# A change to a kernel

A Trainium2 kernel in Tile. Each change is traced through the code before it is run; then its result is given, and at the end why.

## The inputs

From the reference program:

~~~python
D_MODEL = 1024
BATCH = 1
SEQ = 1024
DEPTH = 1
EPS = 1e-6
CHUNK = 128
GM_GROUPS = 8
GM_GROUP_DIM = 64
GM_WIDTH = GM_GROUPS * GM_GROUP_DIM
WINDOW = 128
Q_HEADS = 8
KV_HEADS = 2
Q_PER_KV = Q_HEADS // KV_HEADS
HEAD_DIM = 64
ATTN_WIDTH = Q_HEADS * HEAD_DIM
KV_WIDTH = KV_HEADS * HEAD_DIM
REL_BUCKETS = 32
REL_MAX_EXACT = REL_BUCKETS // 2
REL_MAX_DIST = 128
N_GROUPS_MOE = 4
EXPERTS_PER_GROUP = 4
N_EXPERTS = N_GROUPS_MOE * EXPERTS_PER_GROUP
TOP_K = 2
EXPERT_FF = 512
MASK_VALUE = -1e30
SPLIT_SIZES = (GM_WIDTH, GM_WIDTH, ATTN_WIDTH, KV_WIDTH, KV_WIDTH, D_MODEL, D_MODEL)
SPLIT_POINTS = tuple(int(v) for v in np.cumsum(SPLIT_SIZES)[:-1])
IN_WIDTH = int(sum(SPLIT_SIZES))
kernel_name = "hybrid_gmlp_swa_sink_hiermoe_block"
_drawn_inputs = setup_inputs
def setup_inputs(seed: int = 0) -> dict:
    key = jax.random.key(seed)
    ks = jax.random.split(key, 20)
    f32 = jnp.float32
    nrm = lambda k, shape, scale: jax.random.normal(k, shape, f32) * scale
    L = DEPTH
    return {
        "x": jax.random.normal(ks[0], (BATCH, SEQ, D_MODEL), f32),
        "attn_norm_g": 1.0 + nrm(ks[1], (L, D_MODEL), 0.02),
        "w_in": nrm(ks[2], (L, D_MODEL, IN_WIDTH), D_MODEL ** -0.5),
        "gm_v_norm_g": 1.0 + nrm(ks[3], (L, GM_WIDTH), 0.02),
        "gm_w_spatial": nrm(ks[4], (L, GM_GROUPS, CHUNK, CHUNK), CHUNK ** -0.5),
        "gm_b_spatial": 1.0 + nrm(ks[5], (L, GM_GROUPS, CHUNK), 0.02),
        "attn_sinks": nrm(ks[6], (L, Q_HEADS), 0.5),
        "rel_bias": nrm(ks[7], (REL_BUCKETS, Q_HEADS), 0.5),
        "w_proj_a": nrm(ks[8], (L, GM_WIDTH, D_MODEL), GM_WIDTH ** -0.5),
        "w_proj_b": nrm(ks[9], (L, ATTN_WIDTH, D_MODEL), ATTN_WIDTH ** -0.5),
        "w_out": nrm(ks[10], (L, D_MODEL, D_MODEL), D_MODEL ** -0.5),
        "ffn_norm_g": 1.0 + nrm(ks[11], (L, D_MODEL), 0.02),
        "router_group_w": nrm(ks[12], (L, D_MODEL, N_GROUPS_MOE), D_MODEL ** -0.5),
        "router_group_b": nrm(ks[13], (L, N_GROUPS_MOE), 0.01),
        "router_expert_w": nrm(ks[14], (L, N_GROUPS_MOE, D_MODEL, EXPERTS_PER_GROUP), D_MODEL ** -0.5),
        "router_expert_b": nrm(ks[15], (L, N_GROUPS_MOE, EXPERTS_PER_GROUP), 0.01),
        "expert_w_gate": nrm(ks[16], (L, N_EXPERTS, D_MODEL, EXPERT_FF), D_MODEL ** -0.5),
        "expert_w_up": nrm(ks[17], (L, N_EXPERTS, D_MODEL, EXPERT_FF), D_MODEL ** -0.5),
        "expert_w_down": nrm(ks[18], (L, N_EXPERTS, EXPERT_FF, D_MODEL), EXPERT_FF ** -0.5),
        "final_norm_g": 1.0 + nrm(ks[19], (D_MODEL,), 0.02),
    }
def setup_inputs(seed=0):
    import zlib
    import numpy as np
    out = dict(_drawn_inputs(seed))
    spreads = {}
    factors = {'attn_norm_g': 2.819,
     'gm_v_norm_g': 25.859,
     'gm_b_spatial': 14.624,
     'attn_sinks': 49.842,
     'router_group_b': 42.664,
     'router_expert_b': 64.0,
     'final_norm_g': 8.038,
     'ffn_norm_g': 8.0}
    for name, (base, spread) in spreads.items():
        noise = np.random.default_rng([zlib.crc32(name.encode()), seed]).standard_normal(out[name].shape)
        drawn = base * np.exp(spread * noise) if base else spread * noise
        out[name] = __import__('jax').numpy.asarray(drawn.astype(out[name].dtype))
    for name, factor in factors.items():
        out[name] = (out[name] * factor).astype(out[name].dtype)
    return out
~~~

## The kernel

This version passes the check below. Parts that the changes do not touch are left out, as marked.

~~~python
# ... lines 1 to 3 stand in the diff
import concourse.tile as tile
from concourse import mybir
from concourse._compat import with_exitstack
from concourse.masks import make_identity
F32 = mybir.dt.float32
F32R = mybir.dt.float32r
BF16 = mybir.dt.bfloat16
I32 = mybir.dt.int32
AF = mybir.ActivationFunctionType
ALU = mybir.AluOpType
AX = mybir.AxisListType
PSUM = bass.MemoryType.PSUM
DRAM = bass.MemoryType.DRAM
P = 128
H = P // 2
S = 1024
D = 1024
KT = D // P
NT = S // P
HT = 4
HS = HT * P
NH = 8
HD = 64
GM = 512
NG = 8
NE = 16
NGRP = 4
FF = 512
FK = FF // P
EPS = 1e-6
NEG = -1e30
CAP = S
XW = D + 8
# ... lines 37 to 58 stand in the diff
LOAD_AFTER = {
    **{g: (g + 9,) for g in range(4)}, 4: (15, 16), 5: (17, 18, 19), 6: (13,), 7: (), 8: (14,),
    **{g: (g + 11,) for g in range(9, 13)}, 13: (), 14: (),
}
RSQRT_SEED = float(0x5F3759DF) - 2.0**31 - 13 / 27 * 2.0**23
def dram_ap(ap, offset, dims):
    return bass.AP(tensor=ap.tensor, offset=ap.offset + offset, ap=dims)
@with_exitstack
def kernel_body(
    ctx: ExitStack,
    tc: tile.TileContext,
    x: bass.AP,
    attn_norm_g: bass.AP,
    w_in: bass.AP,
    gm_v_norm_g: bass.AP,
# ... lines 74 to 94 left out
):
# ... lines 96 to 107 left out
    h_d = dram.tile([S, D], F32, name="h_d")
    bias_1 = dram.tile([NH, 384], F32, name="bias_1")
    bias_d = dram.tile([NH, P, 384], F32, name="bias_d")
    const = ctx.enter_context(tc.tile_pool(name="const", bufs=1))
    small = ctx.enter_context(tc.tile_pool(name="small", bufs=2))
# ... lines 113 to 115 left out
    slots = ctx.enter_context(tc.tile_pool(name="slots", bufs=12))
    ps = ctx.enter_context(tc.tile_pool(name="ps", bufs=1, space=PSUM))
# ... lines 118 to 133 left out
        return slots.tile(shape, dt, tag="s8", name=name)
# ... lines 135 to 140 left out
    ident = const.tile([P, P], F32, name="ident")
    make_identity(nc, ident)
    def split_hi_lo(hi, lo, src, scale=None):
        if scale is None:
            nc.scalar.activation(hi, src, AF.Copy)
            return nc.vector.tensor_tensor(lo, src, hi, ALU.subtract)
        nc.scalar.activation(hi, src, AF.Copy, scale=scale)
        return nc.vector.scalar_tensor_tensor(lo, src, scale, hi, ALU.mult, ALU.subtract)
# ... lines 149 to 164 left out
    def keep_warm(bank, n):
        warm = bank("ps_warm")
        for _ in range(n):
            nc.tensor.transpose(warm[:, 0:P], ident, ident)
# ... lines 169 to 188 left out
    def first_row(p):
        if p == len(first_rows_of):
            first_rows_of.append(
                nc.values_load(
                    base_i[0:1, p : p + 1], engines=[mybir.EngineType.SP],
                    min_val=0, max_val=(NE - 1) * CAP,
# ... lines 195 to 197 left out
    class Granules:
# ... lines 199 to 201 left out
        def srcs(self, g):
            p, k = divmod(g, 12)
            if k < KT:
                rows = bass.ds(first_row(p) + k * P, P)
                return [(lambda r: r[:, 0:FF], wg[rows, :]), (lambda r: r[:, FF : 2 * FF], wu[rows, :])]
            return [(lambda r: r, wd[bass.ds(first_row(p) // 2 + (k - KT) * P, P), :])]
        def load(self, g):
# ... lines 209 to 217 left out
            elif at == "early":
                raw = early[0][:, 1, :]
# ... lines 220 to 234 left out
        def high(self, g):
            while len(self.split_tiles) <= g:
                self.take(len(self.split_tiles))
            scale = {"scale": g2T[:, g % 12 : g % 12 + 1]} if g % 12 < KT else {}
            nc.scalar.activation(self.split_tiles[g][:, 0, :], self.raw[g], AF.Copy, **scale)
# ... lines 240 to 247 left out
        def fill(self, g):
            self.high(g)
            self.low(g)
        def load_others(self, g):
            for more in LOAD_AFTER.get(g, (g + 9,)):
                self.load(more)
        def split(self, g):
            self.fill(g)
            self.load_others(g)
    granules = Granules()
    early = []
# ... lines 259 to 278 left out
    def setup_consts(nat):
        rows = (NGRP + 1) * KT
        pt = ps_tp("ps_const")
        for e in range(4):
            nc.tensor.transpose(
                pt[:, e * rows : (e + 1) * rows],
                nat[:, 0:512].rearrange("r (p e) -> r e p", e=4)[:, e, :], ident[0:rows, 0:rows],
            )
        turned = pt[:, 4 * rows : 4 * rows + KT + NG]
        nc.tensor.transpose(turned, nat[0 : KT + NG, 512:640], ident[0 : KT + NG, 0 : KT + NG])
        nc.vector.tensor_copy(g2T, turned[:, 0:KT])
        nc.vector.tensor_copy(bsT, turned[:, KT : KT + NG])
        by_e = pt[:, 0 : 4 * rows].rearrange("p (e x) -> p e x", x=rows)
# ... lines 292 to 314 left out
    ebase = misc[:, 16:32]
# ... lines 316 to 322 left out
    moe = None
    own = islot = cnt_i = dup_i = dup2_i = start_i = base_i = most_i = rank_at = None
    with ExitStack() as dctx:
# ... lines 326 to 350 left out
        def setup_ws(hf):
            wsT = slot8([P, 2, NG, P], F32R, f"wsT_{hf}")
            for hh in range(2):
# ... lines 354 to 362 left out
                for g in range(4):
                    nc.tensor.transpose(pt[:, g * P : (g + 1) * P], w[:, g, :], ident)
                sl = slice(4 * hh, 4 * hh + 4)
# ... lines 366 to 412 left out
        def normed_rows(hf):
# ... lines 414 to 421 left out
            def rstd_steps(i):
                n = n0 + i
                xns[i] = tmp4([P, D], F32, f"xn_{n}")
                ssq = small.tile([P, 1], F32, tag="ssq", name=f"n1_{n}_ssq")
                nc.scalar.activation(xns[i], xts[i], AF.Square, accum_out=ssq)
                ms = small.tile([P, 1], F32, tag="ms", name=f"n1_{n}_ms")
                yield nc.vector.tensor_scalar(ms, ssq, 1.0 / D, EPS, ALU.mult, ALU.add)
                rstds[i] = small.tile([P, 1], F32, tag="rstd", name=f"n1_{n}_rstd")
                yield from rsqrt_steps(rstds[i][:], ms[:], 1, f"n1_{n}")
            def scale(i, gB1):
                nc.vector.scalar_tensor_tensor(xns[i], xts[i], rstds[i], gB1, ALU.mult, ALU.mult)
            def transposed(i):
                for q in range(2):
                    pt = ps_tp(f"ps_x_{n0 + i}_{q}")
                    for k in range(4):
                        nc.tensor.transpose(
                            pt[:, k * P : (k + 1) * P], xns[i][:, (4 * q + k) * P : (4 * q + k + 1) * P], ident
                        )
                    sl = (slice(None), slice(None), slice(i * P, (i + 1) * P))
# ... lines 441 to 443 left out
            return xh, load, rstd_steps, scale, transposed
# ... lines 445 to 448 left out
        def gmlp_v(hf, xh, gmg):
            vln = [slot8([P, HT, GM], F32R, f"vln{i}_{hf}") for i in range(2)]
            accs, acts = {}, []
            def products(i, gs, j):
                t = slice(i * P, (i + 1) * P)
# ... lines 454 to 461 left out
            def normed(i):
# ... lines 463 to 473 left out
                split_hi_lo(vln[0][:, i, :], vln[1][:, i, :], gv, scale=rs[:, 0:1])
# ... lines 475 to 478 left out
        def first_input():
            with tc.manual_schedule(
                engines={
                    mybir.EngineType.SP, mybir.EngineType.Activation, mybir.EngineType.DVE,
                    mybir.EngineType.PE, mybir.EngineType.Pool,
                }
            ):
                keep_warm(ps_sc, WARM)
                xh, load, rstd_steps, scale, transposed = normed_rows(0)
# ... lines 488 to 493 left out
                scale(0, gB1)
# ... lines 495 to 502 left out
                scale(1, gB1)
# ... lines 504 to 511 left out
                scale(2, gB1)
# ... lines 513 to 516 left out
                for i in range(1, HT):
# ... lines 518 to 522 left out
                    if i == 1:
                        run(rstd_steps(3))
                        scale(3, gB1)
# ... lines 526 to 529 left out
        def second_input():
            xh, load, rstd_steps, scale, transposed = normed_rows(1)
            load(0)
            gB1 = load_gB(attn_norm_g[0], "gB1_1")
            for i in range(HT):
                run(rstd_steps(i))
                scale(i, gB1)
# ... lines 537 to 548 left out
        def half(hf, xh, vln, first):
            t0 = hf * HT
            halves = [slice(0, HD), slice(HD, P)]
            tiles = [slice(i * P, (i + 1) * P) for i in range(HT)]
# ... lines 553 to 557 left out
            raws, nat, of_bias = first or ({}, None, None)
            w = col_granule(f"k_{hf}", C_K, raws.get("k"))
# ... lines 560 to 571 left out
            w = col_granule(f"v_{hf}", C_VV, raws.get("v"))
# ... lines 573 to 576 left out
            def values():
                pt = ps_tp(f"ps_vt_{hf}")
                for i in range(HT):
                    nc.tensor.transpose(pt[:, i * P : (i + 1) * P], vT[:, i * P : (i + 1) * P], ident)
# ... lines 581 to 587 left out
            def queries(c, k):
                w, pc = gs[k // 2], slice(c * P, (c + 1) * P)
# ... lines 590 to 598 left out
            for c in range(4):
                for k in (KT - 2, KT - 1):
                    last = queries(c, k)
                for g in range(2):
                    lo = split_hi_lo(
                        qS[g][halves[g], c, :], qS[g][halves[1 - g], c, :], accs[c][halves[g]],
                        scale=HD ** -0.5,
# ... lines 606 to 613 left out
            for g2 in range(NG // 2):
                pp = ps_mm(f"ps_sv_{hf}_{g2}")
                for j in range(2):
                    g = 2 * g2 + j
                    dsl = slice(g * HD, (g + 1) * HD)
# ... lines 619 to 631 left out
            for i in range(HT):
# ... lines 633 to 641 left out
                for k in range(4):
                    nc.tensor.transpose(pt[:, k * P : (k + 1) * P], sv[:, i, k * P : (k + 1) * P], ident)
                sl = (slice(None), slice(None), tiles[i])
# ... lines 645 to 647 left out
            def attn_probs(i, g):
                n = t0 + i
# ... lines 650 to 656 left out
                for j in range(2):
# ... lines 658 to 662 left out
                    for c2 in range(2):
                        c = 2 * j + c2
                        h = 4 * g + c
                        nc.vector.tensor_tensor_reduce(
                            out=sc[:, c, 0:kw], in0=pp[:, c2 * 256 : c2 * 256 + kw],
                            in1=bias[:, h, b0 : b0 + kw], scale=-1.0, scalar=nsinks[:, h : h + 1],
                            op0=ALU.add, op1=ALU.min, accum_out=nm[:, c : c + 1],
                        )
                        nc.scalar.activation(
                            sc[:, c, 0:kw], sc[:, c, 0:kw], AF.Exp, bias=nm[:, c : c + 1], scale=-1.0,
# ... lines 673 to 685 left out
            def attn_values(i, g, sc):
                n = t0 + i
# ... lines 688 to 690 left out
                for kb in range(nk):
                    pt = ps_tp(f"ps_pt_{n}_{g}_{kb}")
                    for c in range(4):
                        nc.tensor.transpose(
                            pt[:, c * P : (c + 1) * P], sc[:, c, kb * P : (kb + 1) * P], ident
# ... lines 696 to 699 left out
                    for part in range(2):
                        nc.tensor.matmul(
                            pv, vt[:, vb, g, :], pT[:, part, :],
                            start=kb + part == 0, stop=kb == nk - 1 and part == 1,
# ... lines 704 to 709 left out
            def gate(br, j, c_gate):
# ... lines 711 to 714 left out
                return th, nc.scalar.activation(th, acc, AF.Tanh, scale=0.5)
            def proj(br, j, wp, srcT):
                acc = ps_mm(f"ps_p{br}{j}_{hf}")
                pc = slice((j % 2) * P, (j % 2 + 1) * P)
# ... lines 719 to 724 left out
            def wp_granule(br, j):
                cs = slice(j * P, (j + 2) * P)
# ... lines 727 to 753 left out
            for j in range(KT):
# ... lines 755 to 763 left out
                for i in range(HT):
                    split_hi_lo(ms[i][:, 0, j, :], ms[i][:, 1, j, :], dst[:, tiles[i]], scale=0.5)
            if hf == 1:
                nonlocal moe
                dctx.close()
                moe = ctx.enter_context(tc.tile_pool(name="moe", bufs=2))
# ... lines 770 to 772 left out
            for i in range(HT):
                nc.sync.dma_start(hs[i // 2][:, i % 2, :], x[(t0 + i) * P : (t0 + i + 1) * P, :])
            xh_next = None
            ssq = small.tile([P, 2, HT], F32, tag="ssq4", name=f"ssq4_{hf}")
            lg = small.tile([P, HT + 2, 20], F32, tag="lg", bufs=1, name=f"lg_{hf}")
            for nh in range(2):
                gs = row_granules(f"wo{nh}_{hf}_", w_out, nh * 512)
                if hf == 1 and nh == 0:
                    early.append(slot8([P, 2, D], F32, "early"))
                    for g in range(9):
                        granules.load(g)
                for i in range(HT):
                    acc = ps_mm(f"ps_o_{hf}_{nh}_{i}")
                    proj_rows(
                        acc, lambda k: ms[i][:, 0, k, :], lambda k: ms[i][:, 1, k, :], gs,
                    )
                    h = hs[i // 2][:, i % 2, nh * 512 : (nh + 1) * 512]
                    nc.vector.tensor_tensor(h, acc, h, ALU.add)
                    last = hf == 1 and nh == 1
                    if hf == 1:
                        for g in SPLIT_AT[nh][i]:
                            granules.split(g)
# ... lines 795 to 804 stand in the diff
                    routed = {i: i for i in range(HT)} if hf == 1 else {1: 0, 3: 2}
                    if nh == 0 or i not in routed:
                        nc.vector.tensor_copy(lg[:, (HT + i // 2) if nh else i, :], pl)
                    else:
                        first = routed[i]
                        steps = route(
                            t0 + first, [hs[t // 2][:, t % 2, :] for t in range(first, i + 1)],
                            ssq[:, :, first : i + 1], lg[:, first : i + 1, :],
                            lg[:, HT + first // 2, :], pl,
                        )
                        if last and i == HT - 2:
                            while next(steps) != t0 + first:
                                pass
                            waiting = steps
                        else:
                            both = [waiting, steps] if last and i == HT - 1 else [steps]
                            for _ in take_turns(*both):
                                pass
                if hf == 0 and nh == 0:
                    xh_next = second_input()
            return xh_next
        def setup_moe():
            nonlocal own, islot, cnt_i, dup_i, dup2_i, start_i, base_i, most_i, rank_at
            own = moe.tile([P, NE, 4], F32, tag="own", bufs=1, name="own")
            for e in range(2):
                nc.gpsimd.memset(own[:, e, :], 0.0)
                nc.gpsimd.memset(own[:, e, e : e + 1], 1.0)
            islot = moe.tile([P, P], BF16, tag="islot", bufs=1, name="islot")
            slot = moe.tile([P, 256], F32, tag="hid", name="slot")[:, 0:P].bitcast(I32)
            nc.gpsimd.iota(slot, pattern=[[1, P]], base=0, channel_multiplier=0)
            nc.vector.tensor_copy(islot, slot)
            ints = moe.tile([P, 6, NE], I32, tag="ints", bufs=1, name="ints")
# ... lines 837 to 848 stand in the diff
            for k in range(4):
                nc.tensor.matmul(
                    pl[:, 0:20], hT[:, k * P : (k + 1) * P], rw[:, 4 * nh + k, :],
                    start=(k == 0), stop=(k == 3),
                )
            return pl[:, 0:20]
        def small_tile(shape, tag, n):
            return small.tile([P, *shape], F32, tag=tag, name=f"{tag}_{n}")
        def take_turns(*chains):
            chains = list(chains)
            while chains:
                for c in list(chains):
                    if next(c, chains) is chains:
                        chains.remove(c)
                    else:
                        yield
        def first_max(mx, oh, vals, name):
            full = list(oh.shape)
            tag = "g" if name[0] == "g" else "e"
            wide = (slice(None),) * (len(full) - 1) + (None,)
            t = small.tile(full, F32, tag=f"ft_{tag}", name=f"ft_{name}")
            r = small.tile(full[:-1], F32, tag=f"fr_{tag}", name=f"fr_{name}")
            d = desc4[(slice(None),) + (None,) * (len(full) - 2) + (slice(None),)].to_broadcast(full)
            yield nc.vector.tensor_reduce(mx, vals, AX.X, ALU.max)
            yield nc.vector.tensor_tensor(t, vals, mx[wide].to_broadcast(full), ALU.is_ge)
            yield nc.vector.tensor_tensor(t, t, d, ALU.mult)
# ... lines 875 to 881 stand in the diff
                    xlate[k // 4][:, k % 4 * P : (k % 4 + 1) * P], rows[:, k * P : (k + 1) * P], oh,
                    start=first and k % 4 == 0, stop=stop and k % 4 == 3,
                )
        def route(n, hs, ssq, lg, lg_first, pl):
            T = len(hs)
            if n == LATE[0]:
                nc.gpsimd.dma_start(early[0][:, 0, :], xs_d[0:P, 0:D])
            for i, h in enumerate(hs):
                nc.scalar.dma_start(h_d[(n + i) * P : (n + i + 1) * P, :], h)
            ms = small_tile([T], "ms2", n)
            yield nc.vector.tensor_tensor(ms, ssq[:, 0, :], ssq[:, 1, :], ALU.add)
            yield nc.vector.tensor_scalar(ms, ms, 1.0 / D, EPS, ALU.mult, ALU.add)
# ... lines 894 to 901 stand in the diff
                rows.append(row)
                nc.scalar.activation(row[:, 0:D], h, AF.Copy, scale=r)
                if n + i in LATE:
                    oh = moe.tile([P, 256], F32, tag="hid", name=f"place_{n}")[:, 0:P]
                    late.append((row, oh))
                nc.gpsimd.tensor_copy(row[:, D + 4 : D + 5].bitcast(I32), ids[:, n + i : n + i + 1])
                nc.gpsimd.memset(row[:, D + 5 : XW], 0.0)
            if n == LATE[-1]:
                granules.high(10)
            l = small_tile([T, 20], "l", n)
            el, gl = small_tile([4 * T, 4], "el", n), small_tile([T, 4], "gl", n)
            elv = el[:].rearrange("p (t g) e -> p t (g e)", t=T)
            for i in range(T):
                r = rstd[:, i : i + 1]
# ... lines 916 to 918 left out
                else:
# ... lines 920 to 922 left out
                    a, b = pl, l[:, i, :]
                for dst, c in ((elv[:, i, :], slice(4, 20)), (gl[:, i, :], slice(0, 4))):
# ... lines 925 to 933 left out
            if n in LATE:
# ... lines 935 to 943 left out
                    gohw[:, :, None].to_broadcast([P, 4 * T, 4]), ALU.mult,
                )
            def ranks():
                yield nc.vector.scalar_tensor_tensor(el2, oh1, -3e38, el, ALU.mult, ALU.add)
                yield from first_max(v2, oh2, el2, f"b{n}")
                expert_onehot(1, oh2)
                yield
                nc.vector.tensor_tensor(eb, eoh[:, 0], eoh[:, 1], ALU.add)
                for i in range(T):
                    o = pr[:, i * NE : (i + 1) * NE]
                    nc.tensor.matmul(o, up_b, eb[:, i, :], start=True, stop=False)
                    if i == 1:
                        nc.tensor.matmul(o, ones_b, eb[:, 0, :], start=False, stop=False)
                    nc.tensor.matmul(o, ones_b, ecum, start=False, stop=True)
# ... lines 958 to 964 stand in the diff
                for i in range(T if n < NT - 1 else 0):
                    yield nc.vector.tensor_tensor(ecum, ecum, eb[:, i, :], ALU.add)
            def weights():
                yield nc.vector.tensor_tensor(
                    ge, gl, gm[:, :, None].to_broadcast([P, T, 4]), ALU.subtract
                )
                nc.scalar.activation(ge, ge, AF.Exp)
                if n == LATE[-1]:
                    granules.high(11)
                expert_onehot(0, oh1)
                yield
                yield nc.vector.tensor_tensor(dv, v2, v1, ALU.subtract)
                yield nc.vector.tensor_tensor(dv, dv, gohw, ALU.mult)
                yield nc.vector.tensor_reduce(
# ... lines 979 to 981 left out
                if n == LATE[-1]:
                    granules.high(12)
                yield nc.vector.tensor_reduce(gsum, ge, AX.X, ALU.add)
            yield from take_turns(ranks(), weights())
            yield n
            sf = small_tile([2, T], "sf", n)
            rk = small_tile([T, NE], "rk", n)
            sp, cw = (
                small.tile([P, 2, T, NE], F32, tag="sp", bufs=3, name=f"{name}_{n}") for name in ("sp", "cw")
            )
            si = small.tile([P, 2, T], I32, tag="si", name=f"si_{n}")
            def places():
                nc.vector.tensor_tensor(
                    rk, pr[:, 0 : T * NE].rearrange("p (t e) -> p t e", e=NE),
                    ebase[:, None, :].to_broadcast([P, T, NE]), ALU.add,
                )
                if n in LATE:
                    yield nc.vector.tensor_scalar(
# ... lines 1000 to 1006 stand in the diff
                yield nc.vector.tensor_copy(si, sf)
            def row_weights():
                yield nc.vector.scalar_tensor_tensor(w[:, 1], e2, 1.0, gsum, ALU.add, ALU.mult)
                yield nc.vector.reciprocal(w[:, 0], w[:, 1])
                yield nc.vector.tensor_tensor(w[:, 1], w[:, 0], e2, ALU.mult)
                for j in range(2):
                    yield nc.vector.tensor_tensor(
                        cw[:, j], eoh[:, j], w[:, j, :, None].to_broadcast([P, T, NE]), ALU.mult
                    )
                yield nc.vector.tensor_tensor(cw[:, 0], cw[:, 0], cw[:, 1], ALU.add)
                for i in range(T):
                    yield nc.vector.tensor_reduce(
                        rows[i][:, D : D + 4], cw[:, 0, i].rearrange("p (g e) -> p e g", e=4),
                        AX.X, ALU.add,
                    )
            yield from take_turns(places(), row_weights())
            for i in range(T):
                for j in range(2):
                    put = nc.gpsimd.indirect_dma_start(
                        out=xs_d[:],
                        out_offset=bass.IndirectOffsetOnAxis(ap=si[:, j, i : i + 1], axis=0),
                        in_=rows[i], in_offset=None,
# ... lines 1029 to 1044 left out
        late = []
        counts = []
        xlate = []
# ... lines 1048 to 1055 left out
    def order_experts():
# ... lines 1057 to 1066 left out
        nc.vector.scalar_tensor_tensor(key, cnt, float(NE * CAP), ebase, ALU.mult, ALU.subtract)
        for e in range(2):
            nc.vector.memset(key[:, e : e + 1], float((4 - e) * S * NE * CAP))
# ... lines 1070 to 1074 left out
            at = square_tile("at")
            nc.vector.tensor_tensor(at, inner(rank), outer(rank_at), ALU.is_equal)
            return at
        at = at_places()
        base = moe.tile([P, NE], F32, tag="base", bufs=1, name="base")
        nc.vector.tensor_tensor(big, at, inner(ebase), ALU.mult)
# ... lines 1081 to 1083 left out
        big, at = square_tile("big_2"), at_places()
# ... lines 1085 to 1087 left out
        most = row_tile([1], "rk", "most")
        nc.vector.tensor_reduce(most, cnt, AX.X, ALU.max)
        nc.vector.tensor_copy(most_i[:, 0:1], most)
# ... lines 1091 to 1093 left out
        place_tables(slice(2, NE), base)
        yield
    def place_tables(ps, base):
        n = ps.stop - ps.start
        cn = cnt[:, ps]
        st = small.tile([P, n], F32, tag="el2", name=f"st_{n}")
        nc.vector.tensor_scalar(st, cn, float(-P), 0.0, ALU.add, ALU.max)
        nc.vector.tensor_tensor(start_i[:, ps], st, base[:, ps], ALU.add)
        dup = small.tile([P, n], F32, tag="oh1", name=f"dup_{n}")
        nc.vector.tensor_scalar(dup, cn, float(P - 1), None, ALU.add)
        up = small.tile([P, n], I32, tag="oh2", name=f"up_{n}")
        nc.vector.tensor_copy(up, dup)
        nc.vector.tensor_scalar(up, up, 7, 7, ALU.logical_shift_right, ALU.logical_shift_left)
        nc.vector.tensor_tensor(dup, up, cn, ALU.subtract)
        for rows, to in ((iota_p, dup_i), (iota_h, dup2_i)):
            far = small.tile([P, n], F32, tag="oh2", name=f"far_{n}")
            nc.vector.tensor_scalar(far, dup, rows, float(NOWHERE), ALU.is_gt, ALU.mult)
            nc.vector.tensor_copy(to[:, ps], far)
    def load_x(src, name, xt=None, **kw):
        if xt is None:
            xt = moe.tile([P, XW], F32, tag="yt", bufs=1, name=f"xt_{name}")
        nc.sync.dma_start(xt, src, **kw)
        return xt
    def transpose_x(xt, name, first=4, meta_src=None, xT=None, pts=None):
# ... lines 1118 to 1125 left out
        for q in range(len(pts), 2):
            pt = ps_tp(f"ps_xT_{name}_{q}")
            for k in range(4):
                nc.tensor.transpose(
                    pt[:, k * P : (k + 1) * P], xt[:, (4 * q + k) * P : (4 * q + k + 1) * P], ident
# ... lines 1131 to 1133 left out
        pieces = [(0, first), (first, 4), (4, 8)] if first < 4 else [(0, 4), (4, 8)]
# ... lines 1135 to 1139 left out
    def gate_up_of(xT, e, accs):
        gu = [
            g[:].rearrange("p s (m f) -> p s m f", f=FF)
            for g in granules.split_tiles[12 * e : 12 * e + KT]
        ]
        def gate_up(f, k):
            fs = slice(f * 256, (f + 1) * 256)
# ... lines 1147 to 1152 left out
        xT, meta, e, dup, name, at=None, keep=False, bank=ps_mm, bank_T=ps_sc, accs=None, done=0
    ):
        at = at or (lambda step: None)
        dn = granules.split_tiles[12 * e + KT : 12 * e + 12]
# ... lines 1157 to 1164 left out
        def hidden_T(f, hid):
            pt = bank_T(f"ps_hT_{name}_{f}")
            for k in range(2):
                nc.tensor.transpose(pt[:, k * P : (k + 1) * P], hid[:, k * P : (k + 1) * P], ident)
            ks = slice(2 * f, 2 * f + 2)
# ... lines 1170 to 1177 left out
        for k in range(4, KT):
            gate_up(0, k)
            if k % 2:
                at(("f0", k))
# ... lines 1182 to 1184 left out
        at(("f1", 5))
# ... lines 1186 to 1190 left out
        nc.vector.tensor_tensor_reduce(
            out=parts, in0=meta[:, 0:4], in1=own[:, e, :], scale=1.0, scalar=0.0,
            op0=ALU.mult, op1=ALU.add, accum_out=cw,
        )
        at(("f1", 7))
        ys = [bank(f"ps_y_{name}_{nh}") for nh in range(2)]
        def down(k):
            order = [(nh, i) for nh in range(2) for i in range(3)]
            if k == 0:
                order.sort(key=lambda o: o[1] == 2)
            for nh, i in order:
                a, b = ((0, 0), (0, 1), (1, 0))[i]
                nc.tensor.matmul(
                    ys[nh], hT[:, a, k, :], dn[k][:, b, nh * 512 : (nh + 1) * 512],
# ... lines 1205 to 1217 left out
        yt = moe.tile([P, XW], F32, tag="yt", bufs=1, name=f"yt_{name}")[:, 0:D]
        nc.scalar.activation(yt[:, 0:512], ys[0], AF.Copy, scale=cw)
        nc.scalar.activation(yt[:, 512:D], ys[1], AF.Copy, scale=cw)
# ... lines 1221 to 1224 left out
        nc.gpsimd.indirect_dma_start(
            out=h_d[:], out_offset=bass.IndirectOffsetOnAxis(ap=idx, axis=0),
            in_=yt, in_offset=None, bounds_check=S - 1, oob_is_err=False, compute_op=ALU.add,
# ... lines 1228 to 1230 left out
    def count_of(e):
        return nc.values_load(cnt_i[0:1, e : e + 1], min_val=0, max_val=S)
    def last_rows(e, n):
        start = nc.values_load(
            start_i[0:1, e : e + 1], engines=[mybir.EngineType.SP],
            min_val=0, max_val=NE * CAP - P,
        )
        meta = moe.tile([P, 8], F32, tag="meta2", bufs=1, name=f"meta2_{e}")
        for part in (slice(0, H), slice(H, P)):
            nc.sync.dma_start(meta[part], xs_d[bass.ds(start + H, H), D:XW], cond=n > P)
# ... lines 1241 to 1245 left out
    def half_tile(xt, xT, meta, e, name, fill):
        w = granules.split_tiles[12 * e : 12 * e + 12]
        gu = [g[:].rearrange("p s (m f) -> p s m f", f=FF) for g in w[:KT]]
        dn = w[KT:]
        hi, lo = slice(0, H), slice(H, P)
        pt = ps_tp(f"ps_xT_{name}")
        for k in range(KT):
            nc.tensor.transpose(pt[:, k * H : (k + 1) * H], xt[lo, k * P : (k + 1) * P], ident[lo, lo])
        xT = xT[:, 0]
        ptk = pt[:].rearrange("p (k t) -> p k t", t=H)
        for ks in (slice(0, 2), slice(2, KT)):
# ... lines 1257 to 1260 left out
        nc.vector.tensor_tensor_reduce(
            out=parts, in0=meta[:, 0:4], in1=own[:, e, :], scale=1.0, scalar=0.0,
# ... lines 1263 to 1283 left out
        def hidden_T(f, hid):
            pt = ps_tp(f"ps_hT_{name}_{f}")[:, 0:P]
            for k in range(2):
                nc.tensor.transpose(
                    pt[:, k * H : (k + 1) * H], hid[:, k * P : (k + 1) * P], ident[hi, hi]
                )
            ks = slice(2 * f, 2 * f + 2)
            split_hi_lo(hT[:, ks, hi], hT[:, ks, lo], pt.rearrange("p (k t) -> p k t", t=H))
        def down(k):
            for nh in range(2):
                for b in range(2):
                    nc.tensor.matmul(
                        ys[nh], hT[:, k, :], dn[k][:, b, nh * 512 : (nh + 1) * 512],
# ... lines 1297 to 1307 left out
        ys = [ps_sc(f"ps_y_{name}_{nh}") for nh in range(2)]
# ... lines 1309 to 1312 left out
        yt = moe.tile([P, XW], F32, tag="yt", bufs=1, name=f"yt_{name}")[hi, 0:D]
        for nh in range(2):
            cs = slice(nh * 512, (nh + 1) * 512)
            low = tmp2(f"ylow_{name}_{nh}")[hi]
            nc.scalar.activation(low, ys[nh][lo], AF.Copy, scale=cw[lo])
            nc.vector.scalar_tensor_tensor(yt[:, cs], ys[nh][hi], cw[hi], low, ALU.mult, ALU.add)
        nc.gpsimd.indirect_dma_start(
            out=h_d[:], out_offset=bass.IndirectOffsetOnAxis(ap=idx[hi], axis=0),
            in_=yt, in_offset=None, bounds_check=S - 1, oob_is_err=False, compute_op=ALU.add,
        )
    def hint(label, stays):
        tc.mark_branch_hint_location(label, hint=stays, engines=[mybir.EngineType.PE])
    def last_tile(e, n, xlast, mlast, fill):
        banks = {"bank": ps_sc, "bank_T": ps_tp}
        xT = xT_last
        def beside(step):
            if step == ("f1", 7):
# ... lines 1330 to 1340 left out
    def middle_tile(own_p, base, start):
        name = "mid"
        xm = granules.raw[18]
        nc.sync.dma_start(xm, xs_d[bass.ds(start, P), 0:D])
        xT, meta = transpose_x(xm, name, meta_src=xs_d[bass.ds(start, P), D:XW], xT=xT_last)
        def weights(k):
            raw, w = granules.raw[19 + k % 5], granules.split_tiles[12 + k % 3]
# ... lines 1348 to 1355 left out
        for k in range(KT):
            w = weights(k)[:].rearrange("p s (m f) -> p s m f", f=FF)
            for f in range(2):
                fs = slice(f * 256, (f + 1) * 256)
# ... lines 1360 to 1364 left out
        for f in range(2):
# ... lines 1366 to 1369 left out
            for k in range(2):
                nc.tensor.transpose(pt[:, k * P : (k + 1) * P], hid[:, k * P : (k + 1) * P], ident)
            ks = slice(2 * f, 2 * f + 2)
# ... lines 1373 to 1377 left out
        nc.vector.tensor_tensor_reduce(
            out=parts, in0=meta[:, 0:4], in1=own_p, scale=1.0, scalar=0.0,
            op0=ALU.mult, op1=ALU.add, accum_out=cw,
        )
        ys = [ps_sc(f"ps_y_{name}_{nh}") for nh in range(2)]
        for k in range(FK):
            w = weights(KT + k)
            for nh in range(2):
                cs = slice(nh * 512, (nh + 1) * 512)
                mm3(ys[nh], hT[:, 0, k, :], hT[:, 1, k, :], w[:, 0, cs], w[:, 1, cs], k == 0, k == FK - 1)
        yt = moe.tile([P, XW], F32, tag="yt", bufs=1, name=f"yt_{name}")[:, 0:D]
        for nh in range(2):
            nc.scalar.activation(yt[:, nh * 512 : (nh + 1) * 512], ys[nh], AF.Copy, scale=cw)
        nc.gpsimd.indirect_dma_start(
            out=h_d[:], out_offset=bass.IndirectOffsetOnAxis(ap=meta[:, 4:5].bitcast(I32), axis=0),
            in_=yt, in_offset=None, bounds_check=S - 1, oob_is_err=False, compute_op=ALU.add,
        )
    def middle_tiles():
# ... lines 1396 to 1398 left out
        with tc.For_i(0, NE, 1) as p:
            p = nc.s_assert_within(p, 0, NE - 1, skip_runtime_bounds_check_because="0 <= p < NE")
            now = moe.tile([P, 8], F32, tag="meta", bufs=4, name="now")
            now_i = now[0:1, 0:2].bitcast(I32)
            nc.sync.dma_start(now_i, tables[:, bass.ds(p, 1)].rearrange("a b -> b a"))
            nc.sync.dma_start(now[:, 4:8], own[:, bass.ds(p, 1), :])
            n = nc.values_load(now_i[0:1, 0:1], min_val=0, max_val=S)
            with tc.If(n > 2 * P):
                base = nc.values_load(
                    now_i[0:1, 1:2], engines=[mybir.EngineType.SP], min_val=0, max_val=(NE - 1) * CAP
                )
                with tc.For_i(1, (n - 1) // P, 1) as j:
                    middle_tile(now[:, 4:8], base, nc.s_assert_within(
                        j * P + base, 0, NE * CAP - P,
                        skip_runtime_bounds_check_because="1 <= j < (n - 1) // P <= 7",
# ... lines 1414 to 1444 stand in the diff
            if k == 0:
                for g in first:
                    granules.split(g)
        last_tile(e, n, *lasts, fill)
        got = {}
        def ahead(step):
            if e == 0 and step == ORDER_AT:
# ... lines 1452 to 1467 stand in the diff
                else:
                    granules.low(g)
                    granules.load_others(g)
            if step == ("y", 2) and e + 2 < NE:
                got["next"] = first_rows(e + 2)
        expert_tile(xT, meta, e, None, f"{e}", ahead, accs=accs, done=2)
        n, *lasts = got["n"]
        xT, meta = got["x"]
        xnext = got.get("next")
    with tc.If(got["most"] > 2 * P, label="many"):
        middle_tiles()
    e = NE - 1
    junk = granules.split_tiles[12][:, 0, :]
    fgB = moe.tile([P, XW], F32, tag="yt", bufs=1, name="fgB")[:, 0:D]
    nc.sync.dma_start(fgB, final_norm_g.partition_broadcast(P))
    def token_rows(meta, dup, name, tag="raw"):
# ... lines 1484 to 1493 left out
        nc.gpsimd.indirect_dma_start(
            out=hr, out_offset=None, in_=h_d[:],
            in_offset=bass.IndirectOffsetOnAxis(ap=idx, axis=0),
            bounds_check=S - 1, oob_is_err=False,
        )
        return hr, idx
    def square(x, ssq):
        n = x.shape[-1]
        nc.scalar.activation(junk[:, 0:n], x, AF.Square, scale=D ** -0.5, accum_out=ssq)
    def rstd_steps(rstd, ms, n, name):
        yield nc.vector.tensor_scalar(ms, ms, EPS, None, ALU.add)
        yield from rsqrt_steps(rstd[:], ms, n, f"n3_{name}")
    def final_scale(row, rstd, g):
        nc.vector.scalar_tensor_tensor(row, row, rstd, g, ALU.mult, ALU.mult)
    def add_rows(ys, cw, rows, name, ghi=None):
        ssq = small.tile([P, 2], F32, tag="nm", name=f"ssqf_{name}")
        for nh in range(2):
            cs = slice(nh * 512, (nh + 1) * 512)
            nc.vector.scalar_tensor_tensor(rows[:, cs], ys[nh], cw, rows[:, cs], ALU.mult, ALU.add)
            square(rows[:, cs], ssq[:, nh : nh + 1])
        if ghi is not None:
            nc.vector.tensor_tensor(ghi, rows[:, 512:D], fgB[:, 512:D], ALU.mult)
        return ssq
    puts = []
    def put(rows, idx):
        p = nc.gpsimd.indirect_dma_start(
            out=out, out_offset=bass.IndirectOffsetOnAxis(ap=idx, axis=0),
            in_=rows, in_offset=None, bounds_check=S - 1, oob_is_err=False,
        )
        for before in puts:
            tc.declare_no_dep(p.ins, before.ins, reason="an expert has a token once")
        puts.append(p)
    def finish(ys, cw, rows, idx, name, also=()):
        ghi = tmp2(f"ghi_{name}")
        ssq = add_rows(ys, cw, rows, name, ghi)
# ... lines 1529 to 1531 left out
        nc.vector.scalar_tensor_tensor(ms, ssq[:, 0:1], EPS, ssq[:, 1:2], ALU.add, ALU.add)
        rstd = small.tile([P, 1], F32, tag="rstdf", name=f"rstdf_{name}")
        rsqrt(rstd[:], ms[:], 1, f"n3_{name}")
        nc.scalar.activation(rows[:, 512:D], ghi, AF.Copy, scale=rstd)
        final_scale(rows[:, 0:512], rstd, fgB[:, 0:512])
        put(rows, idx)
    rows, idx = token_rows(meta, None, f"{e}")
    hb = []
    for m in range(NT):
        h = xt_first[:, 0:D] if m == 6 else granules.raw[12 * NE - 9 + (8 if m == 7 else m)]
        nc.sync.dma_start(h, h_d[m * P : (m + 1) * P, :])
        hb.append(h)
    ssqs = [small.tile([P, 5 - g], F32, tag="ssq4", name=f"ssqf_{g}") for g in range(2)]
    def squares(m):
        square(hb[m], ssqs[m // 4][:, m % 4 : m % 4 + 1])
    def times_g(m):
        nc.vector.tensor_tensor(hb[m], hb[m], fgB, ALU.mult)
    def all_rows(ys, cw, rows, name):
        rstd = [small.tile([P, 5 - g], F32, tag="rstdf", name=f"rstdf_{name}{g}") for g in range(2)]
        steps = [rstd_steps(rstd[g], ssqs[g][:], 5 - g, f"{name}{g}") for g in range(2)]
        def scale(m):
            r = rstd[m // 4][:, m % 4 : m % 4 + 1]
            if m in EARLY_G:
                nc.scalar.activation(hb[m], hb[m], AF.Copy, scale=r)
# ... lines 1556 to 1598 stand in the diff
    ys, cw = expert_tile(xT, meta, e, None, f"{e}", early_squares, keep=True)
    with tc.If(n > P):
        xl, ml = transpose_x(lasts[0], f"{e}l", 1, xT=xT_last)
        pieces = all_rows(ys, cw, rows, f"{e}a")
        next(pieces)
        rows_l, idx_l = token_rows(ml, dup_i[:, e : e + 1], f"{e}l")
        def beside(step):
            if step in BESIDE:
                next(pieces)
        ys_l, cw_l = expert_tile(xl, ml, e, None, f"{e}l", beside, True, *other)
        finish(ys_l, cw_l, rows_l, idx_l, f"{e}l", [(rows, idx)])
    with tc.If(n <= P):
        for _ in all_rows(ys, cw, rows, f"{e}b"):
            pass
        put(rows, idx)
    region.close()
def _constants():
    import numpy as np
# ... lines 1617 to 1635 left out
_OUTS = [((1, 1024, 1024), 'float32')]
def kernel(**inputs):
    import numpy as _np
    import concourse.bacc as _bacc
    import concourse.tile as _tile
    from concourse import mybir as _mybir
    from concourse.bass_utils import run_bass_kernel_spmd as _run
# ... lines 1643 to 1655 left out
    got = tuple(r.results[0][f"out_{i}_dram"] for i in range(len(_OUTS)))
    return got[0]
~~~

## The check

Each version is built for the chip and then run in the instruction-level simulator with its race detector on. The run must end, and the outputs must be finite and agree with the reference within bounds. A version can fail by a data race, a semaphore race, a deadlock, NaN or inf, wrong values, a read of memory that it has not written, or a refusal by the build. The simulator fills memory that was never written with NaN and refuses most reads of bytes that still belong to an earlier tile. Tile gives a tile its slot at its first write; tiles of one tag take their slots in the order in which the code first writes them, while other ready work may be reordered; a deadlock over slots is found when the kernel is built.

## Change 1, to the kernel above

~~~diff
--- before.py
+++ after.py
@@ -1,3 +1,4 @@
+import functools
 import math
 from contextlib import ExitStack
 import concourse.bass as bass
@@ -37,22 +38,25 @@
 NOWHERE = 1 << 20
 C_U, C_V, C_Q, C_K, C_VV, C_GA, C_GB = 0, 512, 1024, 1536, 1664, 1792, 2816
 RSQRT_C2 = (2.0 ** (-26 / 27), 2.0 ** (-8 / 9), 2.0 ** (-2 / 3))
-LATE = (6, 7)
+LATE = (5, 6, 7)
 SPLIT_AT = ((0,), (1,), (2,), (3,)), ((4, 5), (6,), (8,), ())
 FIRST = 3
 AHEAD = {
-    ("k", 1): "h3 l3", ("k", 2): "h4 l4", ("k", 3): "h5 l5", ("f0", 5): "h6",
-    ("f1", 5): "l6 h7", ("f1", 7): "l7 h8 h9", ("y", 0): "l8 l9 h10", ("y", 1): "l10 h11", ("y", 2): "l11",
+    ("k", 1): "h3 l3", ("k", 2): "h4 l4", ("k", 3): "h5 l5", ("f0", 5): "h6 l6",
+    ("f1", 5): "h7 l7 h8", ("f1", 7): "l8 h9", ("y", 0): "l9 h10", ("y", 1): "l10 h11", ("y", 2): "l11",
 }
 AHEAD_0 = {
-    ("f1", 5): "h3 l3", ("f1", 7): "h4 l4 h5", ("y", 0): "l5 h6 l6 h7", ("y", 1): "l7 h8 l8",
+    ("f1", 5): "l0", ("f1", 7): "h1 l1", ("y", 0): "h2 l2", ("y", 1): "h3 l3 h4 l4",
+    ("y", 2): "h5 l5 h6 l6 h7 l7 h8 l8 h9 l9 h10 l10 h11 l11",
+}
+AHEAD_1 = {
+    ("f1", 5): "h0 l0 h1 l1", ("f1", 7): "h2 l2 h3 l3", ("y", 0): "h4 l4 h5 l5 h6 l6", ("y", 1): "h7 l7 h8 l8",
     ("y", 2): "h9 l9 h10 l10 h11 l11",
 }
-ORDER_AT = ("f1", 5)
-HINT_AT = {("f1", 5), ("y", 1)}
+ORDER_AT = ("y", 2)
 RANK_AT = [0, 1, 8, 9, 7, 10, 6, 11, 5, 12, 4, 13, 3, 14, 15, 2]
 WARM = 32
-BESIDE = {("k", 1), ("k", 2), ("k", 3), ("f0", 5), ("f1", 5), ("f1", 7), ("y", 0), ("y", 1)}
+BESIDE = {("f1", 5), ("f1", 7), ("y", 0), ("y", 1)}
 EARLY_G = (0, 1, 4, 5)
 RAW_FIRST = ("t4",) * 4 + ("raw", "raw", "yt", "hT", "early") + ("t4",) * 4 + ("yt", "early")
 RAW_NEXT = ("raw",) * 2 + ("t4",) * 4 + ("rawp",) * 3
@@ -795,10 +799,16 @@
                     if last and i == HT - 1:
                         region.enter_context(
                             tc.manual_schedule(
-                                engines={mybir.EngineType.DVE, mybir.EngineType.Activation}
+                                engines={
+                                    mybir.EngineType.DVE, mybir.EngineType.Activation, mybir.EngineType.PE
+                                }
                             )
                         )
-                    pl = logits(t0 + i, nh, h, ssq[:, nh, i : i + 1])
+                        place(*late[0], range(4), first=True)
+                        between = functools.partial(place, *late[0], range(4, KT), first=True)
+                    else:
+                        between = None
+                    pl = logits(t0 + i, nh, h, ssq[:, nh, i : i + 1], between)
                     if last and i == HT - 1:
                         granules.high(7)
                         granules.high(9)
@@ -837,12 +847,14 @@
             cnt_i, dup_i, dup2_i, start_i, base_i, most_i = (ints[:, i, :] for i in range(6))
             rank_at = moe.tile([P, NE], F32, tag="rank_at", bufs=1, name="rank_at")
             nc.sync.dma_start(rank_at, c_misc[32:48].partition_broadcast(P))
-        def logits(n, nh, h, ssq):
+        def logits(n, nh, h, ssq, between=None):
             junk = tmp2(f"junk_{n}_{nh}")
             nc.scalar.activation(junk, h, AF.Square, accum_out=ssq)
             pt = ps_tp(f"ps_h_{n}_{nh}")
             for k in range(4):
                 nc.tensor.transpose(pt[:, k * P : (k + 1) * P], h[:, k * P : (k + 1) * P], ident)
+            if between:
+                between()
             hT = tmp2(f"hT_{n}_{nh}")
             nc.scalar.activation(hT, pt, AF.Copy)
             pl = ps_sc(f"ps_l_{n}_{nh}")
@@ -875,7 +887,7 @@
             yield nc.vector.tensor_reduce(r, t, AX.X, ALU.max)
             yield nc.vector.tensor_tensor(oh, t, r[wide].to_broadcast(full), ALU.is_equal)
         def place(rows, oh, ks=range(KT), first=False, stop=False):
-            if first:
+            if first and not xlate:
                 xlate.extend(ps_mm(f"ps_late_{q}") for q in range(2))
             for k in ks:
                 nc.tensor.matmul(
@@ -894,8 +906,7 @@
             rstd = small_tile([T], "rstd2", n)
             yield from rsqrt_steps(rstd[:], ms[:], T, f"n2_{n}")
             if n == LATE[-1]:
-                place(*late[0], first=True)
-                place(early[0][:, 0, :], ident, range(4))
+                place(*late[1])
             rows = []
             for i, h in enumerate(hs):
                 row, r = tmp4([P, XW], F32, f"row_{n + i}"), rstd[:, i : i + 1]
@@ -958,7 +969,6 @@
                 if n == NT - 1:
                     nc.tensor.matmul(pc, ones_b, eb[:, 0, :], start=True, stop=False)
                     nc.tensor.matmul(pc, ones_b, ecum, start=False, stop=True)
-                    place(early[0][:, 0, :], ident, range(4, KT))
                 yield
                 if n in LATE:
                     yield nc.vector.tensor_tensor(mine, eoh[:, 0, 0, 0:1], eoh[:, 1, 0, 0:1], ALU.add)
@@ -1000,7 +1010,8 @@
                         oh, islot, rk[:, 0, 0:1], mine, ALU.is_equal, ALU.mult
                     )
                 if n == LATE[-1]:
-                    place(*late[-1], stop=True)
+                    place(*late[-1])
+                    place(early[0][:, 0, :], ident, stop=True)
                 for j in range(2):
                     yield nc.vector.tensor_tensor(sp[:, j], eoh[:, j], rk, ALU.mult)
                 yield nc.vector.tensor_reduce(sf, sp, AX.X, ALU.add)
@@ -1414,31 +1425,29 @@
                     ))
     region.enter_context(
         tc.manual_schedule(
-            engines={mybir.EngineType.PE, mybir.EngineType.SP, mybir.EngineType.Pool}
+            engines={mybir.EngineType.SP, mybir.EngineType.Pool}
         )
     )
     xt_first, xt_last = (tmp4([P, XW], F32, f"xt_{n}") for n in ("first", "last"))
     xT_last = slot8([P, 2, KT, P], F32R, "xT_last")
     n = count_of(0)
     hint("more0", n > P)
+    place_tables(slice(0, 2), ebase)
     xT, meta = transpose_x(None, "0", 2, xs_d[0:P, D:XW], pts=xlate)
-    place_tables(slice(0, 2), ebase)
     ordering = order_experts()
     next(ordering)
     granules.low(7)
     granules.load_others(7)
     xnext = first_rows(1)
     n, *lasts = last_rows(0, n)
-    for g in range(9, 15):
-        if g > 12:
-            granules.high(g)
+    for g in range(9, 12):
         granules.low(g)
         granules.load_others(g)
     nc.scalar.activation(one, one, AF.Silu)
     for e in range(NE - 1):
         accs = [ps_mm(f"ps_gu_{e}_{f}") for f in range(2)]
         gate_up = gate_up_of(xT, e, accs)
-        first = range(12 * e + 12, 12 * e + 12 + (FIRST if e else 0))
+        first = range(12 * e + 12, 12 * e + 12 + (FIRST if e > 1 else 0))
         def fill(k):
             gate_up(0, k)
             gate_up(1, k)
@@ -1452,16 +1461,15 @@
                 next(ordering)
             if step == ("k", 2):
                 got["n"] = last_rows(e + 1, count_of(e + 1))
-            if step == ("f0", 7) and e + 2 == NE:
-                got["most"] = nc.values_load(most_i[0:1, 0:1], min_val=0, max_val=S)
-            if step in HINT_AT:
+            if step == ("f1", 5):
                 if e + 2 < NE:
                     hint(f"more{e + 1}", got["n"][0] > P)
                 else:
+                    got["most"] = nc.values_load(most_i[0:1, 0:1], min_val=0, max_val=S)
                     hint("many", got["most"] > 2 * P)
             if step == ("y", 1):
                 got["x"] = transpose_x(xnext, f"{e + 1}", xT=xT)
-            for part in (AHEAD if e else AHEAD_0).get(step, "").split():
+            for part in (AHEAD_0, AHEAD_1, AHEAD)[min(e, 2)].get(step, "").split():
                 g = 12 * (e + 1) + int(part[1:])
                 if part[0] == "h":
                     granules.high(g)
@@ -1556,43 +1564,41 @@
             else:
                 final_scale(hb[m], r, fgB)
             nc.sync.dma_start(out[m * P : (m + 1) * P, :], hb[m])
+        squares(2)
+        squares(3)
         squares(4)
+        times_g(4)
         ssq = add_rows(ys, cw, rows, name)
         nc.vector.tensor_tensor(ssqs[0][:, 4:5], ssq[:, 0:1], ssq[:, 1:2], ALU.add)
-        squares(5)
-        squares(6)
-        yield
         for _ in steps[0]:
             pass
+        squares(5)
+        yield
+        squares(6)
+        scale(2)
+        yield
         squares(7)
-        yield
-        for m in range(4):
-            scale(m)
-        yield
-        times_g(4)
+        scale(0)
         times_g(5)
-        yield
-        final_scale(rows, rstd[0][:, 4:5], fgB)
         yield
         for _ in range(6):
             next(steps[1])
         yield
         for _ in steps[1]:
             pass
-        yield
+        scale(1)
+        scale(3)
         scale(4)
         scale(6)
-        yield
         scale(5)
         scale(7)
+        final_scale(rows, rstd[0][:, 4:5], fgB)
         yield
     def early_squares(step):
         if step == ("y", 1):
             squares(0)
             squares(1)
         elif step == ("y", 2):
-            squares(2)
-            squares(3)
             times_g(0)
             times_g(1)
     other = ps_sc, ps_tp
~~~

### Trace

1. Hunks in order.
- Import of `functools`.
- `LATE` becomes (5, 6, 7). `AHEAD` is reshuffled, `AHEAD_0` rewritten, `AHEAD_1` added. `ORDER_AT` becomes ("y", 2), `HINT_AT` goes, `BESIDE` shrinks to four steps.
- Router loop: PE joins the manual schedule; `place(*late[0], ...)` is split around the transposes of `logits` (two `ps_mm` banks, `xlate`).
- `place` allocates only if `xlate` is empty.
- `route`: `place(*late[1])` early; the `early[0]` placement moves to the end with `stop=True`.
- Before the expert loop: PE leaves the second region, `place_tables` moves up, and the split loop becomes `range(9, 12)`.
- Expert loop: `first` is empty for e = 0 and 1; hint and `most` move to ("f1", 5); schedule chosen by `min(e, 2)`.
- `all_rows` and `early_squares` are reordered.

2. `xlate` accumulation. The call with `range(4)` and `first=True` starts bank 0 at k=0; k=1..3 run without start onto cleared bits and overwrite. The call with `range(4, KT)` starts bank 1 at k=4; the list is non-empty, so `if first and not xlate` allocates nothing. Later calls accumulate. `place(early[0][:, 0, :], ident, stop=True)` stops at k=3 and k=7. The Trainium skill's PSUM page says the first matmul clears its bank and later ones add where the bit is set. Each bank has one start here, so sums are right.

3. Are `late` rows and masks written before they are read? Token tile 5 (i=1) runs its route to the end, so `late[0]` exists with its mask. Tile 6 stops at `yield n`; its mask is not yet written. Then `take_turns(waiting, steps)` runs `waiting` first, and its first resumed piece does `rk` and the mask write. `place(*late[1])` comes after two yields and the rsqrt steps of tile 7, so it is later in trace order. Tag "hid" takes `moe`'s default of two buffers: `slot`, `place_5`, `place_6`, `place_7`. `place_7` needs `place_5` released, whose readers are the split calls traced before it. Closed.

4. Does the early snapshot match? `if n == LATE[0]` loads `xs_d[0:P, 0:D]` at tile 5, before its scatter, and tiles 5, 6, 7 are then added by matmul. No tile is counted twice or lost, given the tracked dependencies on `xs_d`. Dependency exemptions on the scatters, if any, are in lines left out.

5. `all_rows` yields: after `squares(5)`, after `scale(2)`, after `times_g(5)`, after six rsqrt steps, and at the end: five. The consumer does one `next` plus four `BESIDE` steps: five. `squares(0..3)` and column 4 precede `steps[0]`; `squares(4..7)` precede `steps[1]`; `times_g(4)` and `times_g(5)` follow their squares. The other branch exhausts the generator. Closed.

6. Granule coverage. Granule 12 is made high by `granules.high(12)` in `weights()`, so "l0" without "h0" is right. `AHEAD_0` then has h1..h11 and l0..l11. `AHEAD_1` has all twelve pairs. For e>1, three come from `first` and `AHEAD` gives 3 to 11. No granule is missing.

7. `ORDER_AT` at ("y", 2): "l3" of expert 0 at ("y", 1) is granule 15, and its default successor is `load(24)`, which calls `first_row(2)` and reads `base_i[0:1, 2:3]`. Is that column written by the first `next(ordering)`? The first `yield` and the copy into `base_i` are in lines left out (1081 to 1083 or nearby). The recomputation `big, at = square_tile("big_2"), at_places()` suggests the pause falls just before it, but nothing printed decides it. Not counted as a fault.

8. Where do the raw data of granules 13 and 14 sit, now that the loop stops at 11? `RAW_FIRST` by index: 0-3 "t4", 4-5 "raw", 6 "yt", 7 "hT", 8 "early", 9-12 "t4", 13 "yt", 14 "early". `LOAD_AFTER` has `6: (13,)` and `8: (14,)`, so splitting 6 and 8 in the second router pass already loads 13 into "yt" and 14 into `early[0][:, 1, :]`.
The old loop `range(9, 15)` did `granules.high(13)`, `low(13)`, `high(14)`, `low(14)` before the expert loop. Both raws were consumed, and the buffers released, by then. The new loop lowers only 9, 10 and 11.

9. Who wants "yt" next? The tag is allocated with `moe.tile([P, XW], F32, tag="yt", bufs=1, ...)`: one slot. In the body for e=0 the order is `last_tile(e, n, *lasts, fill)`, then `got = {}`, then `expert_tile(xT, meta, e, None, f"{e}", ahead, ...)`. The new readers of raw 13 are "h1 l1" in `AHEAD_0` at ("f1", 7), run by `ahead` inside that `expert_tile`, after `last_tile`.
`last_tile` computes the overflow rows of expert 0. Its end is in lines left out, but `half_tile` and `expert_tile` both finish by writing a new "yt" tile: `nc.vector.scalar_tensor_tensor(yt[:, cs], ...)` in the former, `nc.scalar.activation(yt[:, 0:512], ys[0], AF.Copy, scale=cw)` in the latter. Whichever it uses, it first-writes a "yt" tile.

10. Run by hand. Slot "yt" holds raw 13, loaded during the router pass. At e=0 the first write of `last_tile`'s `yt` needs raw 13 released, which needs all its accessors done, including `high(13)` on ScalarE and `low(13)`. Can those overtake? The region entered at i = HT-1 keeps `manual_schedule` on DVE and Activation, so both queues follow code order. If DVE writes `yt` (half tile), `low(13)`, presumably DVE as `split_hi_lo` has it, sits behind it on DVE. If ScalarE writes `yt`, `high(13)` sits behind it on ScalarE. Either way the write waits for a reader queued after it: a cycle. The body lies under a condition on n, which `If` schedules as one discrete unit, so the readers outside cannot be moved into it either.

11. Could raw 13 be something other than the one-slot tag? The loader lines 209 to 217 are left out, but the printed branch `elif at == "early":` shows that the string selects the buffer, and "yt" and "hT" name `moe` tags of the expert stage. Could granule 6's "yt" use show the tag is shared safely? Raw 6 is split at `SPLIT_AT[1][1]` and 13 is loaded after it, which fits one slot passed on in sequence. The new order breaks that sequence at the next user.

12. A second instance: granule 14 keeps `early` alive until "l2" at ("y", 0), while `xT_last` from the same tag "s8" is written in `last_tile` earlier. Whether "s8" has a spare slot depends on where split tiles live, which is left out. Possible, not needed.

13. Remaining places: the hint at ("f1", 5) uses `got["n"]` set at ("k", 2), and `got["most"]` is loaded before its hint. `place_tables(slice(0, 2), ebase)` still precedes `last_rows(0, n)`. PE in code order has its producers traced earlier. All close.

14. Weighing: the one-slot "yt" cycle at expert 0 is independent of timing and is met when slots are assigned at build. The `base_i` question would come later and is undecided. Forecast: the build should find a deadlock over slots, with `last_tile`'s `yt` waiting for raw 13, whose readers were moved behind it. The residual doubt lies in the left-out loader and the end of `last_tile`.

Verdict before the run: it deadlocks (chance of passing: 14 in 100).

### Result

The version deadlocked.

~~~text
DeadlockException: Deadlock detected!
Tile yt_0h_6215 (needed by I-6106, BassTileConditionalBlock from kernel.py::1342) is waiting for a slot of tag 'yt' of pool 'moe' (bufs=1); all of that tag's slots are held by raw_e13_5548.
If the tiles on a line above must be live at the same time, raise bufs= for their tag or give some of them another tag.
  line 1659, in kernel: with _tile.TileContext(nc) as tc:
~~~

## Trying a fix

Steps 9 and 10 found it: `yt_0h_6215` waits on tag 'yt' (bufs=1), held by `raw_e13_5548`, whose readers are "h1 l1". The repair must read raw 13 before `last_tile`; step 12's raw 14 in `early` gets the same order.

~~~diff
--- before.py
+++ after.py
@@ -47,5 +47,5 @@
 }
 AHEAD_0 = {
-    ("f1", 5): "l0", ("f1", 7): "h1 l1", ("y", 0): "h2 l2", ("y", 1): "h3 l3 h4 l4",
+    ("f1", 5): "l0", ("y", 1): "h3 l3 h4 l4",
     ("y", 2): "h5 l5 h6 l6 h7 l7 h8 l8 h9 l9 h10 l10 h11 l11",
 }
@@ -1444,4 +1444,6 @@
         granules.low(g)
         granules.load_others(g)
+    for g in (13, 14):
+        granules.fill(g)
     nc.scalar.activation(one, one, AF.Silu)
     for e in range(NE - 1):
~~~

Both raws are consumed before the expert loop, so 'yt' is free for `yt_0h` and `early` for release. Split tiles 13 and 14 are taken there, as in the passing kernel; their `LOAD_AFTER` entries are empty, so no load is lost. Granule 12 is still lowered inside the loop. The main risk is the second fault of step 7: `load(24)` may read `base_i` before the delayed ordering wrote it, though the likely pause comes after that write. Chance of passing: 72 in 100.

The patched version passed the check.

The run confirms that reading raw 13 and raw 14 before the loop removes the deadlock; the patched version was not run on a chip. The patch cures the fault. It gives up the deferral of granules 13 and 14 into the steps of expert 0, while granule 12 and the rest stay deferred. Moving granule 14 was not tested alone, so its need is not proven. That the pause in the ordering follows the write of `base_i` was a guess at left-out lines, and step 7 held it as a doubt, not as a second fault.

## Why change 1 failed

What decides the case is Tile's release rule: a tile keeps its slot until all its accessors are done, and a `bufs=1` tag has no second slot to offer. Before the change, `for g in range(9, 15)` with `if g > 12: granules.high(g)` read raw 13 to the end ahead of the expert loop. That its deferred readers cannot pass the conditional block is likely the manual order of Activation and DVE.

On a chip. The build stops while the instructions are being ordered, so no program exists and nothing reaches a chip.

The trace in hindsight. The verdict was right. Steps 8 to 10 decided it, and the waiter's name `yt_0h` fits the `half_tile` arm that step 10 left open.

Step 1 is loose on one detail: it says that the hint moves to ("f1", 5), but `HINT_AT` already held that step, and the change only drops the second hint at ("y", 1). Recounted, the five yields in `all_rows` meet one `next` and four `BESIDE` steps, and each expert has twelve granules.

Step 7 (`base_i` before `load(24)`) and step 12 (the "s8" slot for `early`) rested on left-out lines. The patched version reads raw 14 before the loop, so step 12's doubt does not arise there and stays open for the failing version. It keeps `ORDER_AT` and still has "l3" at ("y", 1), and it passed, so step 7's doubt brought no failure in that run.

To carry over. When a change moves the last reads of a tile, find the first write that needs its slot, which for a `bufs=1` tag is that of the tag's next tile in code order, conditional blocks included. Check that every read can still run before that write; a read that is kept in code order behind it cannot.
